# A change to a kernel

A Trainium2 kernel in raw Bass. Each change is traced through the code before it is run; then its result is given, and at the end why.

## The inputs

From the reference program:

~~~python
D_MODEL = 1024
BATCH = 1
SEQ = 256
DEPTH = 2
HEAD_DIM = 64
MIX_WIDTH = D_MODEL
DIFF_WIDTH = MIX_WIDTH // 2
MOBA_WIDTH = MIX_WIDTH - DIFF_WIDTH
DIFF_HEADS = DIFF_WIDTH // (2 * HEAD_DIM)
DIFF_V_DIM = 2 * HEAD_DIM
MOBA_HEADS = MOBA_WIDTH // HEAD_DIM
PROJ_WIDTH = 3 * DIFF_WIDTH + 3 * MOBA_WIDTH
N_BIAS_HEADS = DIFF_HEADS + MOBA_HEADS
D_FF = ((8 * D_MODEL // 3 + 127) // 128) * 128
CONV_WIDTH = 3
DIFF_Q_BLOCK = 128
MOBA_BLOCK = 256
MOBA_TOPK = 3
MOBA_Q_CHUNK = 64
REL_BUCKETS = 32
REL_MAX_EXACT = REL_BUCKETS // 2
REL_MAX_DISTANCE = 1024
NORM_EPS = 1e-6
N_HEADS = 8
HEAD_DIM_2 = 128
D_ATTN = N_HEADS * HEAD_DIM_2
Q_BLOCK = 128
FORGET_BIAS = 2.0
D_RNN = D_MODEL
N_RNN_BLOCKS = 16
RNN_BLOCK = D_RNN // N_RNN_BLOCKS
CONV_WIDTH_2 = 4
LRU_C = 8.0
D_FF_2 = 2816
N_IN = 3 * D_ATTN + N_HEADS + 2 * D_RNN + 2 * D_MODEL
_drawn_inputs = setup_inputs
def setup_inputs(seed=0):
    out = dict(first_inputs(seed))
    for name, value in second_inputs(seed + 1).items():
        if name != "x":
            out[name + "_2"] = value
    return out
def setup_inputs(seed=0):
    import zlib
    import numpy as np
    out = dict(_drawn_inputs(seed))
    spreads = {}
    factors = {'ln_attn_g': 3.287,
     'qk_norm_g': 4.87,
     'diff_subln_g': 5.6,
     'ln_ffn_g': 4.079,
     'conv_b': 3.971,
     'ffn1_norm_2': 5.185,
     'mix_norm_2': 4.953,
     'q_norm_2': 8.0,
     'k_norm_2': 8.0,
     'conv_b_2': 3.241,
     'lru_b_a_2': 8.0,
     'lru_b_x_2': 8.0,
     'ffn2_norm_2': 5.849}
    for name, (base, spread) in spreads.items():
        noise = np.random.default_rng([zlib.crc32(name.encode()), seed]).standard_normal(out[name].shape)
        drawn = base * np.exp(spread * noise) if base else spread * noise
        out[name] = __import__('jax').numpy.asarray(drawn.astype(out[name].dtype))
    for name, factor in factors.items():
        out[name] = (out[name] * factor).astype(out[name].dtype)
    return out
~~~

## The kernel

This version passes the check below. Parts that the changes do not touch are left out, as marked.

~~~python
import math
from contextlib import ExitStack
import concourse.bass as bass
from concourse import mybir
F32 = mybir.dt.float32
F32R = mybir.dt.float32r
BF16 = mybir.dt.bfloat16
ALU = mybir.AluOpType
ACT = mybir.ActivationFunctionType
AX_X = mybir.AxisListType.X
P = 128
LAYERS = 2
SEQ = 256
TB = SEQ // P
D = 1024
KT = D // P
# ... lines 17 to 19 left out
CW = 512
STEPS = 6
# ... lines 22 to 27 left out
BIAS_HEADS = 12
HD1 = 64
HD2 = 128
# ... lines 31 to 35 left out
U_FFN, U_WIN, U_WOUT, U_MIX = 33, 12, 4, 40
# ... lines 37 to 45 left out
K_ID, K_TRI, K_ONEU, K_MASK, K_N = 0, 128, 256, 512, 768
# ... lines 47 to 54 left out
        self.eng, self.sem, self.n = eng, sem, 0
    def link(self, ins):
        self.n += 1
        ins.then_inc(self.sem, 1)
        return self.n
    def wait(self, n=None):
        self.eng.wait_ge(self.sem, self.n if n is None else n)
# ... lines 62 to 66 left out
def build_program(nc, a, out):
    with ExitStack() as ctx:
        def sb(name, shape, dt=F32):
            return ctx.enter_context(nc.sbuf_tensor(name, shape, dt))
        def sem(name):
            return ctx.enter_context(nc.semaphore(name))
# ... lines 73 to 77 left out
        y_hi, y_lo = sb("y_hi", [P, KT, SEQ], F32R), sb("y_lo", [P, KT, SEQ], F32R)
# ... lines 79 to 81 left out
        tmp = sb("tmp", [P, 3072])
        t4 = sb("t4", [P, 1024])
# ... lines 84 to 92 left out
        eps = sb("eps", [P, 1])
        neglam = sb("neglam", [P, LAYERS])
        ss = sb("ss", [P, TB])
        std = sb("std", [P, TB])
        rstd = sb("rstd", [P, TB])
        gss = sb("gss", [P, 16])
        gstd = sb("gstd", [P, 16])
        grstd = sb("grstd", [P, 16])
        warm = sb("warm", [1, 4])
# ... lines 102 to 107 stand in the diff
        ident, tri = cst[:, K_ID:K_ID + P], cst[:, K_TRI:K_TRI + P]
        one_u = cst[:, K_ONEU:K_ONEU + 256]
        mask = cst[:, K_MASK:K_MASK + 256]
        bias = big[:, 0:3 * D].rearrange("p (h k) -> p h k", h=BIAS_HEADS)
# ... lines 112 to 122 left out
        def staged(n):
            return stage[:, 1024 * (n % 2):1024 * (n % 2 + 1)].rearrange("p (t c) -> p t c", t=TB)
        sq = t4[:, :].rearrange("p (t c) -> p t c", t=TB)
# ... lines 126 to 129 left out
        xr_t = v_flat.rearrange("p (t s) -> p t s", t=KT)
# ... lines 131 to 137 stand in the diff
        part_sum = stage[:, :].rearrange("p (t c) -> p t c", t=TB)
        sig = big[:, 2 * D:3 * D].rearrange("p (t c) -> p t c", t=TB)
        prow = tmp[:, 0:1024].rearrange("p (n l c) -> p n l c", n=4, l=LAYERS)
# ... lines 141 to 145 left out
        by_key = nc.dram_tensor("by_key", (LAYERS, H2, 384), F32, kind="Internal").ap()
        bank = [ctx.enter_context(nc.psum_tensor(f"bank{i}", [P, 512], F32)) for i in range(8)]
        A, B, C, E = 0, 2, 4, 6
        raw_full = [sem(f"raw_full{s}") for s in range(NS)]
        hi_ready, lo_ready, part_done = sem("hi_ready"), sem("lo_ready"), sem("part_done")
        half_done = sem("half_done")
        x_ready, turned_x, rh_hi, rh_ready = sem("x_ready"), sem("turned_x"), sem("rh_hi"), sem("rh_ready")
        ss_ready, rstd_ready = sem("ss_ready"), sem("rstd_ready")
        silu_ready, prod_ready, turned_g = sem("silu_ready"), sem("prod_ready"), sem("turned_g")
        g_hi_ready, g_ready = sem("g_hi_ready"), sem("g_ready")
# ... lines 156 to 171 stand in the diff
            sem("f_done"), sem("f_staged"), sem("f_turned"), sem("f_abs"), sem("f_exp"), sem("f_ready"), sem("f_summed"), sem("f_copied"),
            sem("decay_ready"))
        st_by_key, ld_decay = sem("st_by_key"), [sem(f"ld_decay{n}") for n in range(3)]
        gate_in, sig_ready, part_ready, merged_ready, turned_m, m_hi, m_ready = (
            sem("gate_in"), sem("sig_ready"), sem("part_ready"), sem("merged_ready"), sem("turned_m"), sem("m_hi"),
            sem("m_ready"))
        side_loaded, gates_loaded, lin_cleared = sem("side_loaded"), sem("gates_loaded"), sem("lin_cleared")
# ... lines 179 to 203 left out
        def pair_at(where, p):
            block, layer = where
            return 8 * layer + p if block == 1 else 8 * LAYERS + 4 * layer + p
# ... lines 207 to 218 left out
            return ((block, layer + 1) if layer + 1 < LAYERS or block == 2 else (2, 0)), 0
# ... lines 220 to 227 stand in the diff
            return bank[C + 2 * c + t]
# ... lines 229 to 232 left out
        def _(sp):
            sp.dma_start(ident, a["const_main"][:, K_ID:K_ID + P]).then_inc(ld_ident, 16)
# ... lines 235 to 375 left out
        def _(pe):
            def three(out_, lh, ll, rh, rl, start, stop):
                pe.matmul(out_, lh, rh, start=start, stop=False, skip_group_check=True)
                pe.matmul(out_, lh, rl, start=False, stop=False, skip_group_check=True)
# ... lines 380 to 386 stand in the diff
                    if ready is not None and t == 0:
                        pe.wait_ge(rh_ready, ready + k + 1)
# ... lines 389 to 397 left out
                    mm.then_inc(part_done, 1)
# ... lines 399 to 404 stand in the diff
                    for kk in range(4):
                        mm = tile(1, kk)
# ... lines 407 to 630 left out
            def turn_staged(n, ready, at, banks):
                pe.wait_ge(ready, at)
                src = staged(n)
                for b in range(2):
                    for i in range(2):
                        for t in range(TB):
                            c = (2 * b + i) * P
                            mm = pe.transpose(bank[banks + b][:, i * SEQ + t * P:i * SEQ + (t + 1) * P],
                                              src[:, t, c:c + P], ident)
                    mm.then_inc(turned_q, 1)
            def scores(where, p):
# ... lines 642 to 651 left out
                for m in range(2):
# ... lines 653 to 659 left out
                    pe.matmul(s[:, 0:256], qk[r, qt, 128:256], qk[r, kt, 0:256], start=True, stop=True,
                              skip_group_check=True)
                    mm = pe.matmul(s[:, 256:384], qk[r, qt, 0:128], qk[r, kt, 0:128], start=True, stop=True,
                                   skip_group_check=True)
# ... lines 664 to 681 stand in the diff
                pe.wait_ge(pt_ready, pair_at(where, 3) + 1)
                for t in range(TB):
                    for p in range(4):
                        o = bank[A + t][:, p * P:(p + 1) * P]
                        pr = probs_d[:, p, :]
                        if t == 0:
                            mm = pe.matmul(o, pr[:, 0:128], v[:, 0, p * P:(p + 1) * P], start=(p == 0), stop=True,
                                           skip_group_check=True)
                        else:
                            pe.matmul(o, pr[:, 128:256], v[:, 0, p * P:(p + 1) * P], start=(p == 0), stop=False,
                                      skip_group_check=True)
                            mm = pe.matmul(o, pr[:, 256:384], v[:, 1, p * P:(p + 1) * P], start=False, stop=True,
# ... lines 694 to 700 stand in the diff
                        for t in range(TB):
                            c = (2 * b + i) * P
                            mm = pe.transpose(bank[A + b][:, i * SEQ + t * P:i * SEQ + (t + 1) * P],
                                              src[:, t, c:c + P], ident)
# ... lines 705 to 731 stand in the diff
                            pe.wait_ge(qk_ready, q0 + 2 * (c - 2) + t + 1)
                    u = u0 + (c + 2 * (n // 2) if l == 0 and c < 2 else 2 * c + n // 2)
                    quarter(u, n // 2, n % 2, (A, B)[c % 2], r_hi, r_lo,
                            KT * norm_at(where, 0) if c == 0 else None, stored)
# ... lines 736 to 745 stand in the diff
                def warm(n):
# ... lines 747 to 826 left out
                part(5, 1)
# ... lines 828 to 852 stand in the diff
                turn_x(where, 1, 0)
# ... lines 854 to 858 left out
            for l in range(LAYERS):
# ... lines 860 to 900 left out
                def turned(n):
                    if n:
                        pe.wait_ge(qk_ready, 8 * LAYERS + 16 * l + 2 * n)
# ... lines 904 to 910 stand in the diff
# ... lines 911 to 1069 left out
        def _(act):
            own = Chain(act, act_own)
            A_ = nc.scalar.activation
            def hi(u, h):
                n = 2 * u + h
                if u < UNITS:
                    if n == 0:
                        act.wait_ge(ld_first, 16)
                    else:
                        act.wait_ge(raw_full[u % NS], landed(u))
                    if n >= NH:
                        act.wait_ge(part_done, n + 1 - NH)
                    A_(w_hi[:, n % NH, :], raw[:, u % NS, HALF * h:HALF * (h + 1)], ACT.Copy).then_inc(hi_ready, 1)
# ... lines 1083 to 1294 left out
            def group_std(count, hd, at):
# ... lines 1296 to 1326 stand in the diff
            loads = [(dst, src, ld_par[kind]) for kind, dst, src in param_loads(a, prow) if kind < 2]
            act.dma_start(loads[0][0], loads[0][1]).then_inc(ld_gain, 16)
            for dst, src, done in loads[1:]:
                act.dma_start(dst, src).then_inc(done, 16)
# ... lines 1331 to 1333 left out
            for l in range(LAYERS):
# ... lines 1335 to 1345 left out
                def lambda_exps():
                    if l == 0:
                        act.wait_ge(lam_sum, 1)
                        A_(lgs[:, 7, 4:8], lgs[:, 7, 0:4], ACT.Exp).then_inc(lam_exp, 1)
                def rnn_logs():
                    if l == 0:
                        act.wait_ge(lam_in, 1)
# ... lines 1353 to 1382 stand in the diff
                       ).then_inc(dn_hi, 1)
# ... lines 1384 to 1406 left out
                hi(u0 + 2, 1)
# ... lines 1408 to 1427 stand in the diff
                hi(u0 + 6, 1)
                rnn_logs()
# ... lines 1430 to 1440 stand in the diff
                hi(u0 + 8, 1)
                store(2, 1)
# ... lines 1443 to 1451 stand in the diff
                hi(u0 + 10, 1)
# ... lines 1453 to 1459 left out
                hi(u0 + 12, 1)
# ... lines 1461 to 1486 stand in the diff
                hi(u0 + 15, 1)
# ... lines 1488 to 1493 left out
            for l in range(LAYERS):
# ... lines 1495 to 1527 left out
                def stage_chunk(n, t):
                    if n == 0:
                        act.wait_ge(rstd_ready, norm_at(where, 1) + 1)
                    if n >= 2 and t == 0:
                        act.wait_ge(turned_q, q0 + 2 * (n - 2) + 2)
                    chunk_wait(u + 2 * n + 1, h + n, t)
                    A_(staged(n)[:, t, :], bank[(A, B)[n % 2] + t][:, :], ACT.Identity, scale=rstd[:, t:t + 1]
                       ).then_inc(rnn_staged, 1)
                def store(n, b):
# ... lines 1537 to 1545 left out
                    for i in range(2):
                        tile = 4 * (n // 2) + 2 * b + i
                        cb = C2_BREST + (KT if n % 2 else 0) + tile
                        last = A_((gr_t if n % 2 else xr_t)[:, tile, :], bank[E + b][:, i * SEQ:(i + 1) * SEQ],
                                  ACT.Gelu_apprx_tanh if n % 2 else ACT.Identity, bias=par2[:, l, cb:cb + 1])
                    last.then_inc(qk_ready, 1)
                def squares_of(n):
# ... lines 1553 to 1559 stand in the diff
                    act.wait_ge(f_done, l + 1)
                    if l:
                        act.wait_ge(st_by_key, 16 * l)
                    A_(sums_f[:, 0:256], bank[C][0:H2, 0:256], ACT.Copy).then_inc(f_staged, 1)
# ... lines 1564 to 1744 left out
        def _(dve):
            own = Chain(dve, dve_own)
            V = nc.vector
            def lo_part(dst, src, hi):
                return V.tensor_tensor(dst, src, hi.bitcast(F32), ALU.subtract)
            def lo(u, h):
                n = 2 * u + h
                if u < UNITS:
                    dve.wait_ge(hi_ready, n + 1)
                    lo_part(w_lo[:, n % NH, :], raw[:, u % NS, HALF * h:HALF * (h + 1)], w_hi[:, n % NH, :]
                            ).then_inc(lo_ready, 1)
# ... lines 1756 to 1777 left out
            def add(src, c, t, scale):
                for a0, n in (((0, 256), (256, 256)) if c == 0 else ((CW, CW),)):
                    V.scalar_tensor_tensor(out=x[:, t, a0:a0 + n], in0=src[:, a0 - CW * c:a0 - CW * c + n], scalar=scale,
                                           in1=x[:, t, a0:a0 + n], op0=ALU.mult, op1=ALU.add
                                           ).then_inc(x_ready, n // 256)
# ... lines 1783 to 1878 left out
            def ffn_conv(where, n, f, u0, h0):
# ... lines 1880 to 2020 left out
# ... lines 2021 to 2027 stand in the diff
                dve.wait_ge(gstd_ready, at + 1)
                own.link(V.reciprocal(grstd[:, 0:count], gstd[:, 0:count]))
                own.wait()
                src = stage[:, 1024 * (n % 2):1024 * (n % 2 + 1)].rearrange("p (g d) -> p g d", d=hd)
                V.tensor_tensor(src, src, grstd[:, 0:count].unsqueeze(2).broadcast_to([P, count, hd]), ALU.mult
                                ).then_inc(done, 1)
            def logits(where, p):
# ... lines 2035 to 2046 left out
                for m in range(2):
# ... lines 2048 to 2052 left out
                    for c, ps, ad in ((0, slice(0, 256), add_), (1, slice(256, 384), low)):
                        n = 2 * m + c
                        last = V.tensor_tensor_reduce(out=probs[:, e, m, ps], in0=bank[C + m][:, ps], in1=ad,
                                                      scale=-1.0, scalar=3e38, op0=ALU.add, op1=ALU.min,
                                                      accum_out=nmax[:, e, n:n + 1])
                last.then_inc(logits_ready, 1)
            def normalise(where, p):
                dve.wait_ge(exp_ready, pair_at(where, p) + 1)
# ... lines 2061 to 2088 stand in the diff
                last.then_inc(att_out, 1)
# ... lines 2090 to 2113 left out
            V.memset(lin_x, 0.0).then_inc(lin_cleared, 1)
# ... lines 2115 to 2120 stand in the diff
                def copy_gains():
                    if l == 0:
                        dve.wait_ge(gain_turned, 1)
                        src = bank[E + 1][:, 0:2 * P].rearrange("p (l c) -> p l c", l=LAYERS)
                        V.tensor_copy(par1[:, :, 0:KT], src[:, :, 0:KT]).then_inc(gain_ready, 1)
# ... lines 2126 to 2190 left out
                def rnn_rest():
                    if l == 0:
# ... lines 2193 to 2196 left out
                        own.link(V.tensor_scalar(par2[:, :, C2_POS:C2_POS + KT], c5, -1.0, None, ALU.mult))
                        own.wait()
# ... lines 2199 to 2209 stand in the diff
                    V.tensor_scalar(v[:, t, off:off + CW], bank[(A, B)[c % 2] + t][:, :], rstd[:, t:t + 1], None,
                                    ALU.mult).then_inc(v_ready, 1)
                def dn_low(b):
                    dve.wait_ge(dn_hi, 2 * l + b + 1)
                    V.scalar_tensor_tensor(out=y_lo[:, 2 * b:2 * b + 2, :], in0=two(A + b),
                                           scalar=par1[:, l, C1_SUB:C1_SUB + 1],
                                           in1=y_hi[:, 2 * b:2 * b + 2, :].bitcast(F32), op0=ALU.mult,
# ... lines 2217 to 2223 stand in the diff
                copy_gains()
# ... lines 2225 to 2264 left out
                lo(u0 + 7, 1)
# ... lines 2266 to 2272 stand in the diff
                lo(u0 + 9, 1)
                logits(where, 1)
                sums(3)
# ... lines 2276 to 2287 stand in the diff
                lo(u0 + 12, 0)
# ... lines 2289 to 2313 stand in the diff
                lo(u0 + 16, 0)
# ... lines 2315 to 2373 left out
                def stage_chunk(n, t):
                    if t == 0:
                        dve.wait_ge(turned_q, q0 + 2 * (n - 2) + 2)
                        dve.wait_ge(side_loaded, 80 * l + 80)
                    chunk_wait(u + 2 * n + 1, h + n, t)
                    V.scalar_tensor_tensor(out=staged(n)[:, t, :], in0=bank[(A, B)[n % 2] + t][:, :],
                                           scalar=rstd[:, t:t + 1], in1=bqkv[:, CW * (n - 4):CW * (n - 3)],
                                           op0=ALU.mult, op1=ALU.add).then_inc(staged_ready, 1)
# ... lines 2382 to 2385 left out
                def copy_v(c, t):
                    chunk_wait(u + 17 + 2 * c, h + 8 + c, t)
                    V.scalar_tensor_tensor(out=v[:, t, CW * c:CW * (c + 1)], in0=bank[(A, B)[c] + t][:, :],
                                           scalar=rstd[:, t:t + 1], in1=bqkv[:, 2 * D + CW * c:2 * D + CW * (c + 1)],
                                           op0=ALU.mult, op1=ALU.add).then_inc(v_ready, 1)
# ... lines 2391 to 2658 left out
~~~

## The check

Each version is built for the chip and then run in the instruction-level simulator with its race detector on. The run must end, and the outputs must be finite and agree with the reference within bounds. A version can fail by a data race, a semaphore race, a deadlock, NaN or inf, wrong values, a read of memory that it has not written, or a refusal by the build. The simulator fills memory that was never written with NaN and refuses most reads of bytes that still belong to an earlier tile. The race detector takes semaphore waits and drains, with what follows from them, as order. Queue order serves between TensorE's matmuls and transposes, except in the row-tile case below; on another engine it does not order a compute instruction's write after an earlier compute instruction's read, whatever the distance. It also counts as data races, when nothing orders them, two engines on one PSUM bank and 32-partition quadrant, reads included; two matmuls from different row tiles of one tiling mode into one bank and quadrant; and two Pool instructions in which different Q7 cores both read or both write the same 16 partitions, the cores being counted from each operand's start partition. A wait on an engine's compute instruction covers its earlier compute instructions. Most reads of SBUF or PSUM bytes last written under another tensor's name are refused, padding included.

## Change 1, to the kernel above

~~~diff
--- before.py
+++ after.py
@@ -102,6 +102,9 @@
         nmax = sb("nmax", [P, 2, 4])
         esum = sb("esum", [P, 2, 4])
         esc = sb("esc", [P, 2, 4])
+        hsum = sb("hsum", [P, 8, 4])
+        hrec = sb("hrec", [P, 8, 4])
+        rsq = sb("rsq", [P, TB, 4])
         lgs = sb("lgs", [P, 8, 16])
         lf = sb("lf", [P, TB * H2])
         sums_f = sb("sums_f", [H2, 384])
@@ -131,7 +134,7 @@
         gr_t = qk[:, 8:16, :]
         probs = tmp[:, 0:1536].rearrange("p (e m k) -> p e m k", e=2, m=2)
         probs_d = tmp[:, 1536:3072].rearrange("p (n k) -> p n k", n=4)
-        probs_t = tmp[:, 1536:2304].rearrange("p (m k) -> p m k", m=2)
+        probs_t = [tmp[:, 1536 + 768 * n:2304 + 768 * n].rearrange("p (m k) -> p m k", m=2) for n in range(2)]
         decay = [d.rearrange("p (m k) -> p m k", m=2) for d in (
             big[:, 3 * D:3 * D + 768], big[:, 3 * D + 768:3 * D + 1536], t4[:, 0:768], tmp[:, 2304:3072])]
         decay01 = big[:, 3 * D:3 * D + 1536].rearrange("p (h k) -> p h k", h=4)
@@ -156,16 +159,17 @@
         spread, factors_ready, scaled = sem("spread"), sem("factors_ready"), sem("scaled")
         conv_main, conv_done, csilu_ready, cprod_ready = (
             sem("conv_main"), sem("conv_done"), sem("csilu_ready"), sem("cprod_ready"))
+        log_ready = sem("log_ready")
         staged_ready, sq_ready, gss_ready, gstd_ready, qn_ready, turned_q, qk_ready = (
             sem("staged_ready"), sem("sq_ready"), sem("gss_ready"), sem("gstd_ready"), sem("qn_ready"),
             sem("turned_q"), sem("qk_ready"))
-        v_ready, q_staged, rnn_staged = sem("v_ready"), sem("q_staged"), sem("rnn_staged")
+        v_ready, rnn_staged = sem("v_ready"), sem("rnn_staged")
         scored, logits_ready, exp_ready, probs_ready, turned_p, pt_ready, pv_done = (
             sem("scored"), sem("logits_ready"), sem("exp_ready"), sem("probs_ready"), sem("turned_p"),
             sem("pt_ready"), sem("pv_done"))
-        att_hi, att_out = sem("att_hi"), sem("att_out")
-        pv_diff, ds_ready, dn_ready, turned_d, dn_hi, dn_out = (
-            sem("pv_diff"), sem("ds_ready"), sem("dn_ready"), sem("turned_d"), sem("dn_hi"), sem("dn_out"))
+        att_hi, att_out, ym_ready, turned_y = sem("att_hi"), sem("att_out"), sem("ym_ready"), sem("turned_y")
+        pv_diff, dn_ready, turned_d, dn_hi, dn_out = (
+            sem("pv_diff"), sem("dn_ready"), sem("turned_d"), sem("dn_hi"), sem("dn_out"))
         lru_conv, lru_lin, lru_gates, lru_m, lru_sqrt, lru_y, lru_hi, lru_done = (
             sem(f"lru_{n}") for n in ("conv", "lin", "gates", "m", "sqrt", "y", "hi", "done"))
         f_done, f_staged, f_turned, f_abs, f_exp, f_ready, f_summed, f_copied, decay_ready = (
@@ -220,8 +224,12 @@
         def att_at(where, p):
             block, layer = where
             return 4 * layer + p - 4 if block == 1 else 4 * LAYERS + 4 * layer + p
+        def probs_at(where, p):
+            return 4 * where[1] + p if where[0] == 1 else 4 * LAYERS + 4 * where[1] + p
         def x_banks(where, n):
-            return (C, C + 1, E, E + 1) if (where[0] == 1 and n == 1) or where == (1, 0) and n == 0 else (B, B + 1, C, C + 1)
+            if where[0] == 1 and n == 1:
+                return (B, B + 1, E, E + 1)
+            return (C, C + 1, E, E + 1) if where == (1, 0) and n == 0 else (B, B + 1, C, C + 1)
         def x_tile(where, n, k):
             return bank[x_banks(where, n)[k % 4]][:, SEQ * (k // 4):SEQ * (k // 4) + SEQ]
         def acc(t, c):
@@ -380,7 +388,7 @@
                 return pe.matmul(out_, ll, rh, start=False, stop=stop, skip_group_check=True)
             def nothing():
                 pass
-            def quarter(u, half, n, banks, oh, ol, ready=None, free=None):
+            def quarter(u, half, n, banks, oh, ol, ready=None, free=None, each=None):
                 def tile(t, kk):
                     k = 4 * half + kk
                     s, c = (2 * u + kk // 2) % NH, CW * (kk % 2)
@@ -399,6 +407,8 @@
                 elif n == 0:
                     pe.wait_ge(lo_ready, 2 * u + 2)
                     for kk in range(4):
+                        if each is not None:
+                            each(kk)
                         mm = tile(0, kk)
                     mm.then_inc(half_done, 1)
                 else:
@@ -664,18 +674,24 @@
                 mm.then_inc(scored, 1)
             def turn(where, p):
                 no = pair_at(where, p)
-                pe.wait_ge(probs_ready, no + 1)
-                if p:
+                if where[0] == 1 and p >= 4:
+                    pe.wait_ge(exp_ready, no + 1)
+                else:
+                    pe.wait_ge(probs_ready, probs_at(where, p) + 1)
+                if where[0] == 1 and p < 4:
+                    if p >= 2:
+                        pe.wait_ge(pt_ready, no - 1)
+                elif p:
                     pe.wait_ge(pt_ready, no)
-                if (where[0] == 1 and p > 4) or (where[0] == 2 and p):
+                if where[0] == 2 and p:
                     pe.wait_ge(att_out, att_at(where, p - 1) + 1)
                 if where[0] == 2 and p == 0:
                     pe.wait_ge(qk_ready, 8 * LAYERS + 16 * where[1] + 16)
-                maps = 1 if where[0] == 1 and p < 4 else 2
-                for m in range(maps):
+                maps = (E + p % 2,) if where[0] == 1 and p < 4 else (E, E + 1)
+                for m, b in enumerate(maps):
                     e = probs[:, p % 2, m, :]
                     for c, at in ((0, 256), (1, 0), (2, 128)):
-                        mm = pe.transpose(bank[E + m][:, 128 * c:128 * c + 128], e[:, at:at + 128], ident)
+                        mm = pe.transpose(bank[b][:, 128 * c:128 * c + 128], e[:, at:at + 128], ident)
                 mm.then_inc(turned_p, 1)
             def weigh_diff(where):
                 pe.wait_ge(v_ready, 4 * where[1] + 2)
@@ -694,7 +710,7 @@
                                            skip_group_check=True)
                     mm.then_inc(pv_diff, 1)
             def turn_diff(where):
-                pe.wait_ge(dn_ready, where[1] + 1)
+                pe.wait_ge(dn_ready, 2 * where[1] + 2)
                 src = staged(0)
                 for b in range(2):
                     for i in range(2):
@@ -705,27 +721,44 @@
                     mm.then_inc(turned_d, 1)
             def weigh(where, p):
                 pe.wait_ge(pt_ready, pair_at(where, p) + 1)
-                if where[0] == 1:
-                    pe.wait_ge(v_ready, 4 * where[1] + 4)
-                else:
-                    pe.wait_ge(v_ready, 4 * LAYERS + 4 * where[1] + 4)
+                pe.wait_ge(v_ready, 4 * LAYERS + 4 * where[1] + 4)
+                pt = probs_t[0]
                 for m in range(2):
-                    if where[0] == 1:
-                        o, c0, n = bank[E][64 * m:64 * m + 64, :], 512 + (2 * (p - 4) + m) * 64, 64
-                    else:
-                        o, c0, n = bank[E + m][:, :], (2 * p + m) * P, P
-                    pe.matmul(o[:, 0:256], v[:, 0, c0:c0 + n], probs_t[:, m, 0:256], start=True, stop=False,
+                    o, c0 = bank[E + m][:, :], (2 * p + m) * P
+                    pe.matmul(o[:, 0:256], v[:, 0, c0:c0 + P], pt[:, m, 0:256], start=True, stop=False,
                               skip_group_check=True)
-                    mm = pe.matmul(o[:, 128:256], v[:, 1, c0:c0 + n], probs_t[:, m, 256:384], start=False,
+                    mm = pe.matmul(o[:, 128:256], v[:, 1, c0:c0 + P], pt[:, m, 256:384], start=False,
                                    stop=True, skip_group_check=True)
                 mm.then_inc(pv_done, 1)
+            def weigh_heads(where, p):
+                pe.wait_ge(pt_ready, pair_at(where, p) + 1)
+                pe.wait_ge(v_ready, 4 * where[1] + 4)
+                if p > 4:
+                    pe.wait_ge(ym_ready, att_at(where, p))
+                pt = probs_t[p % 2]
+                for m in range(2):
+                    c0 = 512 + (2 * (p - 4) + m) * 64
+                    o0, o1 = (bank[B][:, t * P + 64 * m:t * P + 64 * m + 64] for t in range(TB))
+                    pe.matmul(o0, pt[:, m, 0:128], v[:, 0, c0:c0 + 64], start=True, stop=True, skip_group_check=True)
+                    pe.matmul(o1, pt[:, m, 128:256], v[:, 0, c0:c0 + 64], start=True, stop=False,
+                              skip_group_check=True)
+                    mm = pe.matmul(o1, pt[:, m, 256:384], v[:, 1, c0:c0 + 64], start=False, stop=True,
+                                   skip_group_check=True)
+                mm.then_inc(pv_done, 1)
+            def turn_heads(where, p):
+                pe.wait_ge(ym_ready, att_at(where, p) + 1)
+                if p > 4:
+                    pe.wait_ge(att_out, att_at(where, p))
+                for t in range(TB):
+                    mm = pe.transpose(bank[B + 1][:, t * P:(t + 1) * P], staged(1)[:, t, P * (p - 4):P * (p - 3)], ident)
+                mm.then_inc(turned_y, 1)
             pe.wait_ge(ld_ident, 16)
             for l in range(LAYERS):
                 where = (1, l)
                 u0 = base(where)
                 q0 = 8 * l
                 def turned(i):
-                    turn_staged(i, qn_ready, 4 * l + i + 1, (A, B)[i % 2])
+                    turn_staged(i, qn_ready, 8 * l + 2 * i + 2, (A, B)[i % 2])
                 def part(c, n):
                     def stored(t):
                         if c >= 2:
@@ -736,10 +769,12 @@
                 def out_part(n, i):
                     def y_tiles(t):
                         pe.wait_ge(dn_out, 2 * l + 2)
-                        pe.wait_ge(v_ready, 4 * l + 4)
-                    if n == 2 and i == 0:
-                        pe.wait_ge(att_out, att_at(where, 7) + 1)
-                    quarter(u0 + U_WIN + n, n // 2, i, (A, B)[n % 2], y_hi, y_lo, None, y_tiles if n < 2 else None)
+                        if n == 1:
+                            pe.wait_ge(logits_ready, pair_at(where, 7) + 1)
+                    def y_tile(kk):
+                        pe.wait_ge(att_out, att_at(where, 4 + kk) + 1)
+                    quarter(u0 + U_WIN + n, n // 2, i, (A, C)[n % 2], y_hi, y_lo, None, y_tiles if n < 2 else None,
+                            y_tile if n == 2 and i == 0 else None)
                 def first(i):
                     c, n = ((0, 0), (0, 1), (1, 0), (1, 1), (0, 2), (0, 3), (1, 2), (1, 3))[i] if l == 0 else (i // 4, i % 4)
                     part(c, n)
@@ -828,25 +863,29 @@
                 turn(where, 2)
                 scores(where, 4)
                 turn(where, 3)
+                weigh_diff(where)
                 part(5, 2)
-                weigh_diff(where)
                 scores(where, 5)
                 turn(where, 4)
                 part(5, 3)
+                turn_diff(where)
                 scores(where, 6)
-                turn_diff(where)
-                weigh(where, 4)
+                weigh_heads(where, 4)
+                turn(where, 5)
+                turn_heads(where, 4)
+                weigh_heads(where, 5)
                 scores(where, 7)
-                turn(where, 5)
-                weigh(where, 5)
+                turn_heads(where, 5)
+                turn(where, 6)
                 out_part(0, 0)
-                turn(where, 6)
+                weigh_heads(where, 6)
+                turn(where, 7)
                 out_part(0, 1)
-                weigh(where, 6)
+                turn_heads(where, 6)
                 out_part(1, 0)
-                turn(where, 7)
+                weigh_heads(where, 7)
                 out_part(1, 1)
-                weigh(where, 7)
+                turn_heads(where, 7)
                 out_part(2, 0)
                 out_part(2, 1)
                 out_part(3, 0)
@@ -904,7 +943,7 @@
                     if n < 4:
                         turn_staged(n, rnn_staged, 8 * l + 2 * n + 2, E)
                     else:
-                        turn_staged(n, qn_ready, 4 * LAYERS + 4 * l + n - 3, E)
+                        turn_staged(n, qn_ready, 8 * LAYERS + 4 * l + n - 3, E)
                 def turn_merged(c):
                     pe.wait_ge(merged_ready, 4 * l + 2 * c + 2)
                     if c == 0:
@@ -1296,31 +1335,43 @@
                 act.wait_ge(gss_ready, at + 1)
                 A_(gstd[:, 0:count], gss[:, 0:count], ACT.Sqrt, bias=eps[:, :], scale=1.0 / hd
                    ).then_inc(gstd_ready, 1)
+            def group_rstd(count, hd, at):
+                act.wait_ge(gss_ready, at + 1)
+                A_(gstd[:, 0:count], gss[:, 0:count], ACT.Ln, bias=eps[:, :], scale=1.0 / hd).then_inc(log_ready, 1)
+                act.wait_ge(log_ready, at + 1)
+                A_(gstd[:, 0:count], gstd[:, 0:count], ACT.Exp, scale=-0.5).then_inc(gstd_ready, 1)
             def exps(where, p):
                 act.wait_ge(logits_ready, pair_at(where, p) + 1)
                 e = p % 2
                 for m in range(2):
                     for c, cs in ((0, slice(0, 256)), (1, slice(256, 384))):
-                        n = 2 * m + c
+                        n, at = 2 * m + c, 2 * (1 - c) + m
+                        total = hsum[:, p, at:at + 1] if where[0] == 1 else esum[:, e, n:n + 1]
                         last = A_(probs[:, e, m, cs], probs[:, e, m, cs], ACT.Exp, bias=nmax[:, e, n:n + 1],
-                                  scale=-1.0, accum_out=esum[:, e, n:n + 1])
+                                  scale=-1.0, accum_out=total)
                 last.then_inc(exp_ready, 1)
             def copy_turned(where, p):
                 no = pair_at(where, p)
                 act.wait_ge(turned_p, no + 1)
                 if where[0] == 1 and p < 4:
-                    last = A_(probs_d[:, p, :], bank[E][:, 0:384], ACT.Copy)
+                    last = A_(probs_d[:, p, :], bank[E + p % 2][:, 0:384], ACT.Copy)
                 else:
-                    if att_at(where, p):
+                    if where[0] == 1 and p < 6:
+                        act.wait_ge(pv_diff, 2 * where[1] + 2)
+                    elif where[0] == 1:
+                        act.wait_ge(pv_done, att_at(where, p) - 1)
+                    else:
                         act.wait_ge(pv_done, att_at(where, p))
+                    pt = probs_t[p % 2 if where[0] == 1 else 0]
                     for m in range(2):
-                        last = A_(probs_t[:, m, :], bank[E + m][:, 0:384], ACT.Copy)
+                        last = A_(pt[:, m, :], bank[E + m][:, 0:384], ACT.Copy)
                 last.then_inc(pt_ready, 1)
             def att_high(where, p):
-                act.wait_ge(pv_done, att_at(where, p) + 1)
                 if where[0] == 1:
-                    last = A_(y_hi[:, p, :], bank[E][:, 0:SEQ], ACT.Copy)
+                    act.wait_ge(turned_y, att_at(where, p) + 1)
+                    last = A_(y_hi[:, p, :], bank[B + 1][:, 0:SEQ], ACT.Copy)
                 else:
+                    act.wait_ge(pv_done, att_at(where, p) + 1)
                     for m in range(2):
                         last = A_(y_hi[:, 2 * p + m, :], bank[E + m][:, 0:SEQ], ACT.Copy)
                 last.then_inc(att_hi, 1)
@@ -1353,30 +1404,23 @@
                         own.link(A_(lgs[:, 1, :], lgs[:, 0, :], ACT.Exp))
                         own.wait()
                         A_(lgs[:, 2, :], lgs[:, 1, :], ACT.Ln, bias=1.0).then_inc(lam_log, 1)
-                def stage_chunk(i, t):
+                def squares_of(i, t):
                     if i == 0:
                         act.wait_ge(rstd_ready, norm_at(where, 0) + 1)
-                    if t == 0 and i >= 2:
-                        act.wait_ge(turned_q, q0 + 2 * (i - 2) + 2)
+                    if t == 0 and 5 * l + i:
+                        act.wait_ge(gss_ready, 5 * l + i)
                     chunk_wait(u0 + (2 if (l, i) == (0, 0) else 2 * i + 1), h0 + i, t)
-                    A_(staged(i)[:, t, :], bank[(A, B)[i % 2] + t][:, :], ACT.Identity, scale=rstd[:, t:t + 1]
-                       ).then_inc(q_staged, 1)
-                def squares_of(i):
-                    if 5 * l + i:
-                        act.wait_ge(gss_ready, 5 * l + i)
-                    act.wait_ge(q_staged, 8 * l + 2 * i + 2)
-                    A_(sq, staged(i), ACT.Square).then_inc(sq_ready, 1)
+                    A_(sq[:, t, :], bank[(A, B)[i % 2] + t][:, :], ACT.Square, scale=rstd[:, t:t + 1]
+                       ).then_inc(sq_ready, 1)
                 def deviations(i):
-                    group_std(16, HD1, 5 * l + i)
-                def stage_diff(t):
+                    group_rstd(16, HD1, 5 * l + i)
+                def squares_diff(t):
+                    if t == 0:
+                        act.wait_ge(gss_ready, 5 * l + 4)
                     act.wait_ge(pv_diff, 2 * l + t + 1)
-                    A_(staged(0)[:, t, :], bank[A + t][:, :], ACT.Copy).then_inc(ds_ready, 1)
-                def squares_diff():
-                    act.wait_ge(ds_ready, 2 * l + 2)
-                    act.wait_ge(gss_ready, 5 * l + 4)
-                    A_(sq, staged(0), ACT.Square).then_inc(sq_ready, 1)
+                    A_(sq[:, t, :], bank[A + t][:, :], ACT.Square).then_inc(sq_ready, 1)
                 def deviations_diff():
-                    group_std(8, HD2, 5 * l + 4)
+                    group_rstd(8, HD2, 5 * l + 4)
                 def dn_high(b):
                     act.wait_ge(turned_d, 2 * l + b + 1)
                     A_(y_hi[:, 2 * b:2 * b + 2, :], two(A + b), ACT.Identity, scale=par1[:, l, C1_SUB:C1_SUB + 1]
@@ -1408,20 +1452,19 @@
                 hi(u0 + 3, 0)
                 hi(u0 + 3, 1)
                 deviation_x(where, 0)
+                nc.scalar.preload_act_table_set("natural_log_exp_and_others")
                 hi(u0 + 4, 0)
                 hi(u0 + 4, 1)
-                stage_chunk(0, 0)
-                stage_chunk(0, 1)
-                squares_of(0)
-                stage_chunk(1, 0)
+                squares_of(0, 0)
+                squares_of(0, 1)
                 deviations(0)
                 wf_high()
                 hi(u0 + 5, 0)
                 hi(u0 + 5, 1)
                 store(0, 0)
-                stage_chunk(1, 1)
                 store(0, 1)
-                squares_of(1)
+                squares_of(1, 0)
+                squares_of(1, 1)
                 lambda_exps()
                 deviations(1)
                 hi(u0 + 6, 0)
@@ -1430,11 +1473,10 @@
                 store(1, 0)
                 store(1, 1)
                 hi(u0 + 7, 0)
-                stage_chunk(2, 0)
+                squares_of(2, 0)
                 hi(u0 + 7, 1)
                 hi(u0 + 8, 0)
-                stage_chunk(2, 1)
-                squares_of(2)
+                squares_of(2, 1)
                 deviations(2)
                 exps(where, 0)
                 store(2, 0)
@@ -1443,9 +1485,8 @@
                 hi(u0 + 9, 0)
                 hi(u0 + 9, 1)
                 hi(u0 + 10, 0)
-                stage_chunk(3, 0)
-                stage_chunk(3, 1)
-                squares_of(3)
+                squares_of(3, 0)
+                squares_of(3, 1)
                 copy_turned(where, 0)
                 deviations(3)
                 exps(where, 1)
@@ -1461,26 +1502,25 @@
                 copy_turned(where, 1)
                 copy_turned(where, 2)
                 copy_turned(where, 3)
+                squares_diff(0)
+                squares_diff(1)
                 exps(where, 4)
-                stage_diff(1)
-                stage_diff(0)
-                squares_diff()
+                deviations_diff()
                 copy_turned(where, 4)
-                deviations_diff()
                 exps(where, 5)
                 dn_high(0)
                 dn_high(1)
+                copy_turned(where, 5)
                 att_high(where, 4)
                 exps(where, 6)
-                copy_turned(where, 5)
                 hi(u0 + 13, 0)
                 hi(u0 + 13, 1)
+                copy_turned(where, 6)
+                att_high(where, 5)
                 hi(u0 + 14, 0)
-                att_high(where, 5)
-                copy_turned(where, 6)
                 exps(where, 7)
+                hi(u0 + 14, 1)
                 att_high(where, 6)
-                hi(u0 + 14, 1)
                 copy_turned(where, 7)
                 hi(u0 + 15, 0)
                 att_high(where, 7)
@@ -1553,7 +1593,7 @@
                     at = 5 * LAYERS + 4 * l + n - 4
                     act.wait_ge(staged_ready, 8 * l + 2 * (n - 4) + 2)
                     act.wait_ge(gss_ready, at)
-                    A_(sq, staged(n), ACT.Square).then_inc(sq_ready, 1)
+                    A_(sq, staged(n), ACT.Square).then_inc(sq_ready, 2)
                 def deviations(n):
                     group_std(8, HD2, 5 * LAYERS + 4 * l + n - 4)
                 def forget_copy():
@@ -2021,7 +2061,7 @@
                 lo(u0 + 34, 0)
                 lo(u0 + 34, 1)
             def head_sums(count, hd, at):
-                dve.wait_ge(sq_ready, at + 1)
+                dve.wait_ge(sq_ready, 2 * at + 2)
                 V.tensor_reduce(gss[:, 0:count], t4[:, :].rearrange("p (g d) -> p g d", d=hd), AX_X, ALU.add
                                 ).then_inc(gss_ready, 1)
             def head_scale(n, count, hd, at, done):
@@ -2061,28 +2101,43 @@
                 e = p % 2
                 own.link(V.reciprocal(esc[:, e, :], esum[:, e, :]))
                 own.wait()
-                if where[0] == 1 and p < 4:
-                    l = where[1]
-                    own.link(V.tensor_scalar(esc[:, e, 2:4], esc[:, e, 2:4], neglam[:, l:l + 1], None, ALU.mult))
+                for m in range(2):
                     for c, cs in ((0, slice(0, 256)), (1, slice(256, 384))):
-                        own.link(V.tensor_scalar(probs[:, e, 0, cs], probs[:, e, 0, cs], esc[:, e, c:c + 1], None,
-                                                 ALU.mult))
-                    own.wait()
-                    for c, cs in ((0, slice(0, 256)), (1, slice(256, 384))):
-                        last = V.scalar_tensor_tensor(out=probs[:, e, 0, cs], in0=probs[:, e, 1, cs],
-                                                      scalar=esc[:, e, 2 + c:3 + c], in1=probs[:, e, 0, cs],
-                                                      op0=ALU.mult, op1=ALU.add)
-                else:
-                    for m in range(2):
-                        for c, cs in ((0, slice(0, 256)), (1, slice(256, 384))):
-                            n = 2 * m + c
-                            last = V.tensor_scalar(probs[:, e, m, cs], probs[:, e, m, cs], esc[:, e, n:n + 1], None,
-                                                   ALU.mult)
+                        n = 2 * m + c
+                        last = V.tensor_scalar(probs[:, e, m, cs], probs[:, e, m, cs], esc[:, e, n:n + 1], None,
+                                               ALU.mult)
                 last.then_inc(probs_ready, 1)
+            def combine(where, p):
+                l, e = where[1], p % 2
+                dve.wait_ge(exp_ready, pair_at(where, p) + 1)
+                own.link(V.reciprocal(hrec[:, p, :], hsum[:, p, :]))
+                own.wait()
+                first_, second = (src[:, p, :].rearrange("p (t m) -> p m t", m=2)[:, m, :]
+                                  for m, src in ((0, hsum), (1, hrec)))
+                own.link(V.scalar_tensor_tensor(out=esc[:, e, 0:2], in0=first_, scalar=neglam[:, l:l + 1], in1=second,
+                                                op0=ALU.mult, op1=ALU.mult))
+                own.wait()
+                for t, cs in ((1, slice(0, 256)), (0, slice(256, 384))):
+                    last = V.scalar_tensor_tensor(out=probs[:, e, 0, cs], in0=probs[:, e, 1, cs],
+                                                  scalar=esc[:, e, t:t + 1], in1=probs[:, e, 0, cs],
+                                                  op0=ALU.mult, op1=ALU.add)
+                last.then_inc(probs_ready, 1)
+            def recips(where, p):
+                dve.wait_ge(exp_ready, pair_at(where, p) + 1)
+                own.link(V.reciprocal(hrec[:, p, :], hsum[:, p, :]))
+                own.wait()
+            def scale_heads(where, p):
+                dve.wait_ge(pv_done, att_at(where, p) + 1)
+                if p == 4:
+                    dve.wait_ge(turned_q, 8 * where[1] + 8)
+                V.tensor_tensor(staged(1)[:, :, P * (p - 4):P * (p - 3)].rearrange("p t (m d) -> p t m d", m=2),
+                                bank[B][:, 0:SEQ].rearrange("p (t m d) -> p t m d", t=TB, m=2),
+                                hrec[:, p, :].rearrange("p (t m) -> p t m", t=TB).unsqueeze(3)
+                                .broadcast_to([P, TB, 2, HD1]), ALU.mult).then_inc(ym_ready, 1)
             def att_low(where, p):
                 dve.wait_ge(att_hi, att_at(where, p) + 1)
                 if where[0] == 1:
-                    last = lo_part(y_lo[:, p, :], bank[E][:, 0:SEQ], y_hi[:, p, :])
+                    last = lo_part(y_lo[:, p, :], bank[B + 1][:, 0:SEQ], y_hi[:, p, :])
                 else:
                     for m in range(2):
                         last = lo_part(y_lo[:, 2 * p + m, :], bank[E + m][:, 0:SEQ], y_hi[:, 2 * p + m, :])
@@ -2115,6 +2170,7 @@
             for l in range(LAYERS):
                 where = (1, l)
                 u0, h0 = base(where), half0(where)
+                q0 = 8 * l
                 def lo_first(u, h):
                     if l == 0:
                         lo(u, h)
@@ -2199,11 +2255,39 @@
                 def sums(i):
                     head_sums(16, HD1, 5 * l + i)
                 def scale(i):
-                    head_scale(i, 16, HD1, 5 * l + i, qn_ready)
+                    dve.wait_ge(gstd_ready, 5 * l + i + 1)
+                    own.link(V.tensor_tensor(grstd[:, :].rearrange("p (t g) -> p t g", t=TB),
+                                             gstd[:, :].rearrange("p (t g) -> p t g", t=TB),
+                                             rstd[:, :].unsqueeze(2).broadcast_to([P, TB, 8]), ALU.mult))
+                    own.wait()
+                    if i >= 2:
+                        dve.wait_ge(turned_q, q0 + 2 * (i - 2) + 2)
+                    for t in range(TB):
+                        V.tensor_tensor(staged(i)[:, t, :].rearrange("p (g d) -> p g d", d=HD1),
+                                        bank[(A, B)[i % 2] + t][:, :].rearrange("p (g d) -> p g d", d=HD1),
+                                        grstd[:, 8 * t:8 * t + 8].unsqueeze(2).broadcast_to([P, 8, HD1]), ALU.mult
+                                        ).then_inc(qn_ready, 1)
+                def diff_recips():
+                    return hrec[:, 0:4, :].rearrange("p h (t m) -> p m t h", m=2)[:, 0, :, :]
+                def square_recips():
+                    own.link(V.tensor_tensor(rsq[:, :, :], diff_recips(), diff_recips(), ALU.mult))
                 def sums_diff():
-                    head_sums(8, HD2, 5 * l + 4)
+                    dve.wait_ge(sq_ready, 2 * (5 * l + 4) + 2)
+                    own.link(V.tensor_reduce(gss[:, 0:8], t4[:, :].rearrange("p (g d) -> p g d", d=HD2), AX_X, ALU.add))
+                    own.wait()
+                    V.tensor_tensor(gss[:, 0:8].rearrange("p (t h) -> p t h", t=TB),
+                                    gss[:, 0:8].rearrange("p (t h) -> p t h", t=TB), rsq[:, :, :], ALU.mult
+                                    ).then_inc(gss_ready, 1)
                 def scale_diff():
-                    head_scale(0, 8, HD2, 5 * l + 4, dn_ready)
+                    dve.wait_ge(gstd_ready, 5 * l + 4 + 1)
+                    own.link(V.tensor_tensor(grstd[:, 0:8].rearrange("p (t h) -> p t h", t=TB),
+                                             gstd[:, 0:8].rearrange("p (t h) -> p t h", t=TB), diff_recips(), ALU.mult))
+                    own.wait()
+                    for t in range(TB):
+                        V.tensor_tensor(staged(0)[:, t, :].rearrange("p (h d) -> p h d", d=HD2),
+                                        bank[A + t][:, :].rearrange("p (h d) -> p h d", d=HD2),
+                                        grstd[:, 4 * t:4 * t + 4].unsqueeze(2).broadcast_to([P, 4, HD2]), ALU.mult
+                                        ).then_inc(dn_ready, 1)
                 def copy_v(c, t):
                     off = CW * (c - 4)
                     chunk_wait(u0 + 2 * c + 1, h0 + c, t)
@@ -2217,7 +2301,7 @@
                                            op1=ALU.subtract).then_inc(dn_out, 1)
                 def add_out(c, t):
                     chunk_wait(u0 + U_WIN + 2 + c, h0 + 6 + c, t)
-                    add(bank[(A, B)[c] + t], c, t, 1.0)
+                    add(bank[(A, C)[c] + t], c, t, 1.0)
                 def low_first(k):
                     if l == 0:
                         norm_lo(where, 0, k)
@@ -2266,7 +2350,7 @@
                 sums(2)
                 logits(where, 0)
                 scale(2)
-                normalise(where, 0)
+                combine(where, 0)
                 lo(u0 + 8, 0)
                 lo(u0 + 8, 1)
                 lo(u0 + 9, 0)
@@ -2276,12 +2360,13 @@
                 lo(u0 + 10, 0)
                 scale(3)
                 logits(where, 2)
-                normalise(where, 1)
+                combine(where, 1)
                 logits(where, 3)
-                normalise(where, 2)
+                combine(where, 2)
                 lo(u0 + 10, 1)
                 lo(u0 + 11, 0)
-                normalise(where, 3)
+                combine(where, 3)
+                square_recips()
                 copy_v(4, 0)
                 copy_v(4, 1)
                 lo(u0 + 11, 1)
@@ -2289,25 +2374,29 @@
                 lo(u0 + 12, 1)
                 logits(where, 4)
                 copy_v(5, 0)
-                normalise(where, 4)
+                recips(where, 4)
+                copy_v(5, 1)
                 logits(where, 5)
                 sums_diff()
                 scale_diff()
-                copy_v(5, 1)
+                recips(where, 5)
                 logits(where, 6)
-                normalise(where, 5)
-                att_low(where, 4)
+                scale_heads(where, 4)
                 dn_low(0)
                 dn_low(1)
-                normalise(where, 6)
+                scale_heads(where, 5)
+                recips(where, 6)
+                logits(where, 7)
+                att_low(where, 4)
                 lo(u0 + 13, 0)
                 lo(u0 + 13, 1)
                 att_low(where, 5)
-                logits(where, 7)
+                scale_heads(where, 6)
+                recips(where, 7)
+                lo(u0 + 14, 0)
                 att_low(where, 6)
-                normalise(where, 7)
-                lo(u0 + 14, 0)
                 lo(u0 + 14, 1)
+                scale_heads(where, 7)
                 lo(u0 + 15, 0)
                 att_low(where, 7)
                 lo(u0 + 15, 1)
~~~

### Trace

1. Hunks in order.
   - New tensors hsum, hrec, rsq (128, 128 and 32 bytes per partition).
   - `probs_t` becomes two views of tmp[1536:3072].
   - Semaphores: q_staged and ds_ready go; log_ready, ym_ready and turned_y come.
   - `probs_at` is added, and x_banks for (1,l), n=1 becomes (B,B+1,E,E+1).
   - `quarter` gains `each`.
   - `turn`, `weigh`, `weigh_heads` and `turn_heads`: banks B, B+1, E, E+1.
   - `out_part` moves from (A,B) to (A,C), and the PE order changes.
   - ACT: `group_rstd` (Ln, Exp), squares straight from PSUM, new copy_turned waits, new order.
   - DVE: head_sums counts two per chunk; combine, recips, scale_heads, scale, sums_diff and scale_diff are new or rewritten.

2. sq_ready counts. Block 1 adds 2 per chunk for four chunks plus 2 for diff, so 10 per layer. `sq_ready, 2 * at + 2` with at=5l+i gives 2 at the first trip, 10 at the diff sums of layer 0, and 12 at layer 1, i=0. Block 2 increments by 2 with at=5·LAYERS+…, so its first wait is 22 after 20. The counts agree.

3. Other counts. qn_ready is 8 per layer in block 1 (`8 * l + 2 * i + 2`), and block 2 starts at 8·LAYERS+1 for n=4. dn_ready is 2 per layer. probs_ready is 4 per layer from combine, then 4 per layer from normalise from 4·LAYERS on, as probs_at says. log_ready runs 5 per layer, like gss_ready. All match.

4. Is reading A/B by squares and scale safe against PE? scale(i) waits gstd_ready, hence the ACT squares. turn_staged rewrites the bank only after qn_ready for both t. part(c≥2) waits `qk_ready, q0 + 2 * (c - 2) + t + 1`, after store. Every writer is behind its readers.

5. gss, gstd and grstd reuse. sums(i+1) waits squares(i+1), which ACT issues after deviations(i), and a wait on an engine's compute instruction covers its earlier compute instructions. The Ln of i waits gss_ready from DVE, after scale(i-1) in the printed DVE part; the first two chunks' DVE order is left out. The in-place Exp waits log_ready. The grstd write follows gstd_ready, which reaches back past the previous grstd reads.

6. Differential arithmetic. exps stores totals at 2(1-c)+m: columns 0:256 (t=1) go to 2+m, columns 256:384 to m. combine's `"p (t m) -> p m t"` gives per-t values, esc[t]=s0·neglam/s1, so the output is s0 times the wanted one. sums_diff multiplies the squares by 1/s0², and scale_diff multiplies by 1/s0. Both use t-major, head-minor order, matching g=4t+h from t4. The eps term also comes out at its original scale.

7. Same-engine hazards on esc and hrec. combine(2) rewrites esc[:,0,0:2], read by combine(0). Between them stands `own.link(V.reciprocal(hrec…))` with own.wait, which covers earlier DVE instructions. rsq is linked without an immediate wait, but sums_diff does own.wait before reading it. Every hsum slot used is written by exps before exp_ready.

8. Accumulation in weigh_heads, bank 2. For m=0, o0 (columns 0:64) starts and finishes. o1 (columns 128:192) starts, clearing the bank's bits but not its data, and its second matmul adds at once. m=1 repeats at 64 and 192. The Trainium skill's PSUM page says first_mm clears bits over the whole bank and quadrants; no open group is cut, since each o1 closes before the next start.

9. Bank B and B+1 owners. weigh_heads(4) waits v_ready 4l+4, after copy_v(5,0) and (5,1). weigh_heads(5) waits ym_ready 1, the read by scale_heads(4). turn_heads(5) waits att_out 1, past att_high(4) and att_low(4) on bank 3. The last, p=7, waits 3 and 3. scale_heads(4) also waits turned_q 8 before overwriting staged(1).

10. Layout. pt columns 0:128 are queries t=0, 128:384 are t=1 over two key tiles; output column t·128+64m+d suits `"p (t m d) -> p t m d"`. The transpose yields partition 64m+d, y_hi tile p. scale_heads has one PSUM input, and three free dims per operand.

11. probs_t against probs_d. Pairs 4 and 5 wait `pv_diff, 2l+2`, so weigh_diff has finished with tmp[1536:3072]. Pairs 6 and 7 wait pv_done of p-2 (att_at(6)-1=1). E banks: turn(2) waits pt_ready of pair 0, turn(4) all four copies. turn(1) now writes bank E+1; copy_gains' read there precedes combine on DVE. Other early users of E+1, if any, are left out.

12. Can the new order deadlock? weigh_diff needs copy_turned(3) and copy_v(4,·), both ahead of anything that needs part(5,2) as far as printed. squares_diff then releases exps(4), turn(4) and part(5,3). DVE goes copy_v(5,1), logits(5), sums_diff, scale_diff; ACT's deviations_diff needs only sums_diff, whose scores(5) precedes turn(4). turn_diff then releases dn_high, dn_low and copy_turned(5).

13. Later: turn_heads(4) needs scale_heads(4), after logits(6), whose scores(6) is earlier. recips(6) needs exps(6), after att_high(4), whose turned_y is earlier. turn_heads(5) needs att_low(4), after logits(7), whose scores(7) is earlier on PE. No cycle there.

14. turn(7) stands before out_part(0,1) and needs exps(7), behind `hi(u0 + 14, 0)`, which waits part_done 2u0+29-NH. NH is left out. The previous order had turn(6) before out_part(0,1), waiting att_out of pair 5, with att_high(5) behind the same hi, so that bound was already met after out_part(0,0). Then hi(u0+14,1) precedes att_high(6), needed by out_part(2,0) and weigh_heads(7) only after out_part(0,1) has released its unit. hi(u0+15,0) precedes att_high(7), after out_part(1,1).

15. out_part. n=0 waits dn_out, past all reads of A. n=1 in C waits logits_ready of pair 7. `each(kk)` waits att_out of pair 4+kk for y tile 4+kk, though the opening branch of quarter is left out; the printed `elif n == 0` loop serves the second half. x_banks leaves C for E and takes B, freed by scale_heads(7) and att_low(7), which precede add_out on DVE. The FFN's own bank use is left out.

16. Operand legality. Ln and Exp fit the preloaded set natural_log_exp_and_others, and the ScalarE page says it holds both; Square and Copy are claimed as fillers only in part (cheap functions). The compiler places loads where needed.

17. Weighing. No printed line yields a fault. The riskiest new access is weigh_heads writing bank B, closed by `pe.wait_ge(ym_ready, att_at(where, p))`. Residual risk sits in turn(1) on E+1 and the unseen FFN beginning. The forecast is a pass.

Verdict before the run: it passes the check (chance of passing: 77 in 100).

### Result

The version passed the check.

## Why change 1 passed

A near version failed with a data race:

~~~text
PsumBankConflict: PSUM bank conflict (core 0): DVE READ(bank4) and the earlier PE WRITE(bank4) both use PSUM bank 4, partitions 0-31, and nothing orders them: the earlier instruction is PE instruction #433 and engine DVE is only synchronized with PE instructions through #423.
Prior Instruction I-1307 :  PE Matmult out=[dt.float32@bank4_set+448:[[512, 128], [1, 64]]] in=[dt.float32@v_set+576:[[2048, 128], [1, 64]], dt.float32@tmp_set+1920:[[3072, 128], [1, 128]]] start_tensor_calc=True stop_tensor_calc=True tile_size=(128, 128) tile_position=(0, 0) 
[cut]
~~~

From that version to this one (the hunks that bear on the fault; 5 others are left out):

~~~diff
--- before.py
+++ after.py
@@ -227,8 +227,8 @@
         def probs_at(where, p):
             return 4 * where[1] + p if where[0] == 1 else 4 * LAYERS + 4 * where[1] + p
-        def side(p, t):
-            return bank[(C, E)[p % 2] + t][:, 384:512]
         def x_banks(where, n):
-            return (C, C + 1, E, E + 1) if (where[0] == 1 and n == 1) or where == (1, 0) and n == 0 else (B, B + 1, C, C + 1)
+            if where[0] == 1 and n == 1:
+                return (B, B + 1, E, E + 1)
+            return (C, C + 1, E, E + 1) if where == (1, 0) and n == 0 else (B, B + 1, C, C + 1)
         def x_tile(where, n, k):
             return bank[x_banks(where, n)[k % 4]][:, SEQ * (k // 4):SEQ * (k // 4) + SEQ]
@@ -734,20 +734,22 @@
                 pe.wait_ge(pt_ready, pair_at(where, p) + 1)
                 pe.wait_ge(v_ready, 4 * where[1] + 4)
-                if p >= 6:
-                    pe.wait_ge(att_out, att_at(where, p - 2) + 1)
+                if p > 4:
+                    pe.wait_ge(ym_ready, att_at(where, p))
                 pt = probs_t[p % 2]
                 for m in range(2):
                     c0 = 512 + (2 * (p - 4) + m) * 64
-                    pe.matmul(side(p, 0)[:, 64 * m:64 * m + 64], pt[:, m, 0:128], v[:, 0, c0:c0 + 64], start=True,
-                              stop=True, skip_group_check=True)
-                    pe.matmul(side(p, 1)[:, 64 * m:64 * m + 64], pt[:, m, 128:256], v[:, 0, c0:c0 + 64], start=True,
-                              stop=False, skip_group_check=True)
-                    mm = pe.matmul(side(p, 1)[:, 64 * m:64 * m + 64], pt[:, m, 256:384], v[:, 1, c0:c0 + 64],
-                                   start=False, stop=True, skip_group_check=True)
+                    o0, o1 = (bank[B][:, t * P + 64 * m:t * P + 64 * m + 64] for t in range(TB))
+                    pe.matmul(o0, pt[:, m, 0:128], v[:, 0, c0:c0 + 64], start=True, stop=True, skip_group_check=True)
+                    pe.matmul(o1, pt[:, m, 128:256], v[:, 0, c0:c0 + 64], start=True, stop=False,
+                              skip_group_check=True)
+                    mm = pe.matmul(o1, pt[:, m, 256:384], v[:, 1, c0:c0 + 64], start=False, stop=True,
+                                   skip_group_check=True)
                 mm.then_inc(pv_done, 1)
             def turn_heads(where, p):
-                pe.wait_ge(ym_ready, 2 * att_at(where, p) + 2)
+                pe.wait_ge(ym_ready, att_at(where, p) + 1)
+                if p > 4:
+                    pe.wait_ge(att_out, att_at(where, p))
                 for t in range(TB):
-                    mm = pe.transpose(side(p, t), staged(1)[:, t, P * (p - 4):P * (p - 3)], ident)
+                    mm = pe.transpose(bank[B + 1][:, t * P:(t + 1) * P], staged(1)[:, t, P * (p - 4):P * (p - 3)], ident)
                 mm.then_inc(turned_y, 1)
             pe.wait_ge(ld_ident, 16)
~~~

The easiest thing to break is the bank given to the head outputs. `weigh_heads` runs between `scores` calls, while DVE's `logits` reads `bank[C + m]`. This version uses `o0, o1 = (bank[B][:, t * P + 64 * m:t * P + 64 * m + 64] for t in range(TB))`. Bank 2's earlier DVE reads, in `copy_v`, are covered by `pe.wait_ge(v_ready, 4 * where[1] + 4)`, and each later write by `pe.wait_ge(ym_ready, att_at(where, p))`.

The near version wrote `side(p, t)`, columns 384:512 of bank C or E. Its message shows PE #433 writing `bank4_set+448` from `v_set+576` and `tmp_set+1920`. That is C=4, t=0, m=1, with c0=576, so p=4. The columns miss the scores (0:384), but not the bank. The DVE reader is likely `logits` of pair 6: its wait and the near version's PE order are not printed, but the message has DVE synchronized only through #423, before #433. The layer is not printed.

The deciding rule, from the message and the PSUM skill page, is that two engines on one bank and quadrant need an order even on disjoint columns. On bank B, `scale_heads` waits `pv_done` before it reads. `out_part` also left B for C, behind `logits_ready` of pair 7.

On a chip. No chip run of this version is shown, and a pass in the simulator leaves that open.

The trace in hindsight. The forecast was right. Step 9 decided it: `v_ready`, `ym_ready` and `att_out` order each head write on banks 2 and 3 after the reads before it. Step 15 adds the `logits_ready` wait that guards `out_part` on C.

One statement in step 15 is false: "x_banks leaves C for E and takes B". The old tuple (C, C+1, E, E+1) already held E; B and B+1 replace C and C+1.

The recounted values hold: `sq_ready` 12 at layer 1, then 22 after 20; `pv_done` 1 for pair 6; `part_done` 2u0+29-NH.

Steps 5, 11, 14 and 15 left doubts on unprinted lines: early DVE order, earlier users of E+1, NH, quarter's opening branch and the FFN's banks. The pass settles these for the simulator only.

To carry over. When matmul results move into spare columns of a PSUM bank, check the waits against every other engine using that bank and quadrant, not just the same columns.
